# A change to a kernel

A Trainium2 kernel in raw Bass. Each change is traced through the code before it is run; then its result is given, and at the end why.

## The inputs

From the reference program:

~~~python
D_MODEL = 2048
BATCH = 1
SEQ = 128
DEPTH = 2
DEC_BATCH = 1
DEC_SEQ = 128
PAST_LEN = 128
GRID_W = 64
N_MIXERS = 2
NA_HEADS = 16
NA_HEAD_DIM = D_MODEL // NA_HEADS
NA_WIN_ROWS = 8
NA_WIN_COLS = 16
GLA_HEADS = 4
GLA_KEY_DIM = D_MODEL // 2
GLA_VAL_DIM = D_MODEL
GLA_DK = GLA_KEY_DIM // GLA_HEADS
GLA_DV = GLA_VAL_DIM // GLA_HEADS
GLA_GATE_RANK = 16
GLA_GATE_NORM = 16.0
GLA_CHUNK = 64
D_FF = 4 * D_MODEL
ROPE_THETA = 10000.0
EPS = 1e-6
ATTN_Q_BLOCK = 128
N_NA_LAYERS = (DEPTH + 1) // 2
N_GLA_LAYERS = DEPTH // 2
NEG_INF = -1e30
kernel_name = 'hybrid_natten_gla_diffusion_step'
_drawn_inputs = setup_inputs
def setup_inputs(seed: int = 0) -> dict:
    key = jax.random.key(seed)
    ks = jax.random.split(key, 24)
    nrm = lambda k, shape, s: jax.random.normal(k, shape, jnp.float32) * s
    d = D_MODEL
    return {
        'x_prompt': nrm(ks[0], (BATCH, SEQ, d), 1.0),
        'x_sample': nrm(ks[1], (DEC_BATCH, DEC_SEQ, d), 1.0),
        'cache_na_k': nrm(ks[2], (DEC_BATCH, N_NA_LAYERS, NA_HEADS, PAST_LEN, NA_HEAD_DIM), 1.0),
        'cache_na_v': nrm(ks[3], (DEC_BATCH, N_NA_LAYERS, NA_HEADS, PAST_LEN, NA_HEAD_DIM), 1.0),
        'state_gla': nrm(ks[4], (DEC_BATCH, N_GLA_LAYERS, 2, GLA_HEADS, GLA_DK, GLA_DV), 1.0),
        'c': nrm(ks[5], (DEC_BATCH, d), 1.0),
        'c_ctx': nrm(ks[6], (d,), 1.0),
        'w_ada': nrm(ks[7], (DEPTH, d, 6 * d), 0.5 * d ** -0.5),
        'b_ada': nrm(ks[8], (DEPTH, 6 * d), 0.01),
        'norm_g': 1.0 + nrm(ks[9], (DEPTH, 4, d), 0.01),
        'w_qkv_na': nrm(ks[10], (N_NA_LAYERS, d, 3 * d), d ** -0.5),
        'w_o_na': nrm(ks[11], (N_NA_LAYERS, d, d), d ** -0.5),
        'rpb_na': nrm(ks[12], (N_NA_LAYERS, NA_HEADS, 2 * NA_WIN_ROWS - 1, 2 * NA_WIN_COLS - 1), 0.1),
        'w_qkvg_gla': nrm(ks[13], (N_GLA_LAYERS, d, 2 * GLA_KEY_DIM + 2 * GLA_VAL_DIM), d ** -0.5),
        'w_a1_gla': nrm(ks[14], (N_GLA_LAYERS, 2, d, GLA_GATE_RANK), d ** -0.5),
        'w_a2_gla': nrm(ks[15], (N_GLA_LAYERS, 2, GLA_GATE_RANK, GLA_KEY_DIM), GLA_GATE_RANK ** -0.5),
        'b_a_gla': nrm(ks[16], (N_GLA_LAYERS, 2, GLA_KEY_DIM), 0.1),
        'g_head_gla': 1.0 + nrm(ks[17], (N_GLA_LAYERS, GLA_DV), 0.01),
        'w_o_gla': nrm(ks[18], (N_GLA_LAYERS, GLA_VAL_DIM, d), GLA_VAL_DIM ** -0.5),
        'w1_mlp': nrm(ks[19], (DEPTH, d, D_FF), d ** -0.5),
        'w2_mlp': nrm(ks[20], (DEPTH, D_FF, d), D_FF ** -0.5),
    }
def setup_inputs(seed=0):
    import zlib
    import numpy as np
    out = dict(_drawn_inputs(seed))
    spreads = {}
    factors = {'state_gla': 15.741,
     'norm_g': 3.66,
     'rpb_na': 4.019,
     'g_head_gla': 64.0,
     'cache_na_k': 8.0,
     'cache_na_v': 8.0}
    for name, (base, spread) in spreads.items():
        noise = np.random.default_rng([zlib.crc32(name.encode()), seed]).standard_normal(out[name].shape)
        drawn = base * np.exp(spread * noise) if base else spread * noise
        out[name] = __import__('jax').numpy.asarray(drawn.astype(out[name].dtype))
    for name, factor in factors.items():
        out[name] = (out[name] * factor).astype(out[name].dtype)
    return out
~~~

## The kernel

This version passes the check below. Parts that the changes do not touch are left out, as marked.

~~~python
import concourse.bass as bass
from concourse import mybir
from contextlib import ExitStack
import numpy as np
P = 128
D = 2048
KC = D // P
TOK = 128
T2 = 2 * TOK
FF = 4 * D
HID_GROUPS = FF // D
ADA = 6 * D
UNIT_ROWS = 1024
UKC = UNIT_ROWS // P
# ... lines 15 to 22 left out
GLA_H = 4
DK = 256
DV = 512
KEY = GLA_H * DK
# ... lines 27 to 31 left out
GATE_NORM = 16.0
NEG = -1e30
ADA_BLOCKS = ADA // P
def shape_tables():
# ... lines 36 to 47 left out
    after = [same & (s > t), same & (s < t)]
    gates = [m.astype(np.float32) / np.float32(GATE_NORM) for m in upto + after]
# ... lines 50 to 55 left out
    gla = np.concatenate(gates + [np.cos(ang).astype(np.float32), np.sin(ang).astype(np.float32)], axis=1)
    return base, window, gla
def build_program(nc, x_prompt, x_sample, cache_na_k, cache_na_v, state_gla, c, c_ctx, w_ada, b_ada, norm_g,
# ... lines 59 to 69 left out
    with ctx:
# ... lines 71 to 73 left out
        def sem(name):
            if name not in sems:
                sems[name] = ctx.enter_context(nc.semaphore(name))
            return sems[name]
# ... lines 78 to 82 left out
        TMP = sb("TMP", [P, 2 * KC * T2])
# ... lines 84 to 197 left out
        def attention_tensor(pe, ada_rows, ada_select):
# ... lines 199 to 202 left out
            def scores(i, first=False):
                pe.wait_ge(sem("qk_staged"), i + 1)
                pe.wait_ge(sem("kcache_staged"), i + 1)
                if not first:
# ... lines 207 to 237 left out
            def pair(i, last=False):
# ... lines 239 to 242 left out
                if not last:
# ... lines 244 to 251 left out
        def attention_scalar(act, ada_row):
            actv = nc.scalar.activation
            def turned_k(i):
                act.wait_ge(k_turned, i + 2)
                actv(KCT, TURN_B[:, 0:W], ACT.Copy).then_inc(sem("kct_ready"), 1)
                actv(NEWK[:, ds(i * W, W)], TURN_B[:, W:2 * W], ACT.Copy).then_inc(sem("newk_staged"), 1)
            def pair(i, last=False):
                act.wait_ge(sem("negmax_ready"), i + 1)
                for p in range(2):
                    actv(PROB[p][:, 0:P], SCORE_B[p][:, 0:P], ACT.Exp, bias=NEGMAX[:, 2 * p:2 * p + 1],
                         accum_out=ROWSUM[:, 2 * p:2 * p + 1])
                    end = actv(PROB[p][:, P:3 * P], SCORE_B[p][:, P:3 * P], ACT.Exp,
# ... lines 264 to 266 left out
                for p in range(2):
                    act.wait_ge(sem("probs_turned"), i * 2 + (p + 1))
                    actv(PROBT[p], PROBT_B[p][:, 0:3 * P], ACT.Copy).then_inc(sem("probt_ready"), 1)
                if not last:
# ... lines 271 to 278 left out
            for g in range(4):
                actv(HM[:, 4 * g:4 * g + 4, 0:T2], QK[:, 4 * g:4 * g + 4, :], ACT.Copy).then_inc(sem("o_hi"), 1)
        def attention_vector(dve, link, ada_mod):
# ... lines 282 to 284 left out
            def stage(i, first=False):
                if not first:
                    dve.wait_ge(sem("scores_done"), i * 2)
                ts(QS, QK[:, ds(i * 2, 2), :], NA_SCALE, None, ALU.mult)
                ts(KS, QK[:, ds(i * 2 + NA_H, 2), :], 1.0, None, ALU.mult).then_inc(sem("qk_staged"), 1)
            def pair(i, last=False):
# ... lines 291 to 302 left out
                if not last:
                    stage(i + 1)
# ... lines 305 to 316 left out
            stage(0, True)
# ... lines 318 to 320 left out
            for g in range(4):
                q = slice(4 * g, 4 * g + 4)
                dve.wait_ge(sem("o_hi"), g + 1)
                tt(HM[:, q, T2:2 * T2], QK[:, q, :], HM[:, q, 0:T2].bitcast(f32), ALU.subtract).then_inc(h_ready, 1)
        def attention_pool(pool):
            pool.wait_ge(bank_free, 4 + 2 * M_WO0)
            pool.dma_start(new_na_v[0, 0].rearrange("h t d -> t h d"),
                           VN[:, 0, :].rearrange("p (h d) -> p h d", h=NA_H)).then_inc(sem("newv_out"), 16)
            with pool.Fori(0, PAIRS) as i:
                pool.wait_ge(sem("kcache_in"), 16)
                pool.wait_ge(k_turned, i + 1)
                nc.gpsimd.tensor_copy(KCACHE, KCACHES[:, ds(i * W, W)]).then_inc(sem("kcache_staged"), 1)
                pool.wait_ge(sem("vcache_in"), 16)
                pool.wait_ge(pair_done, i + 1)
                nc.gpsimd.tensor_copy(VCACHE, VCACHES[:, ds(i * W, W)])
                nc.gpsimd.tensor_copy(VS, VN[:, :, ds(i * W, W)]).then_inc(sem("v_staged"), 1)
            pool.wait_ge(sem("newk_staged"), PAIRS)
            pool.dma_start(new_na_k[0, 0].rearrange("h t d -> t h d"),
                           NEWK.rearrange("p (h d) -> p h d", h=NA_H)).then_inc(sem("newk_out"), 16)
            pool.wait_ge(pair_done, 1 + PAIRS)
            pool.wait_ge(sem("newv_out"), 16)
            nc.gpsimd.memset(SCR[:, 2 * S4:3 * S4], 0.0).then_inc(y_zero, 1)
        QG = SCR[:, 0:S4 // 2].rearrange("p (s n) -> p s n", s=2)
        KG = SCR[:, S4 // 2:S4].rearrange("p (s n) -> p s n", s=2)
        QKG = SCR[:, 0:S4].rearrange("p (x s n) -> p x s n", x=2, s=2)
        VG = SCR[:, S4:2 * S4].rearrange("p (s n) -> p s n", s=2)
        GG = SCR[:, 2 * S4:3 * S4].rearrange("p (s n) -> p s n", s=2)
        A1 = SCR[:, 2 * S4:2 * S4 + KC * 64].rearrange("p (c n) -> p c n", c=KC)
        ROT = SCR[:, 2 * S4:3 * S4].rearrange("p (x r h n) -> p x r h n", x=2, r=4, h=2 * GLA_H)
        CUM_TAB = [CB[:, 0:P], CB[:, P:2 * P]]
        AFTER_TAB = [CB[:, 2 * P:3 * P], CB[:, 3 * P:4 * P]]
        COS = CB[:, 4 * P:5 * P].rearrange("p (h n) -> p h n", h=2)
        SIN = CB[:, 5 * P:6 * P].rearrange("p (h n) -> p h n", h=2)
        W2A = CB[0:64, 768:768 + KEY]
        LOWR = CB[0:64, 1792:2048]
        FREE_A = GLA_A[:, 2:4, :].rearrange("p a n -> p (a n)")
        FREE_B = GLA_B[:, 2:4, :].rearrange("p a n -> p (a n)")
        ST0 = FREE_A[:, 0:2048].rearrange("p (d j v) -> p d j v", d=2, j=2)
        FINAL = FREE_A[:, 2048:4096].rearrange("p (d j v) -> p d j v", d=2, j=2)
        ST1 = FREE_B[:, 0:2048].rearrange("p (d j v) -> p d j v", d=2, j=2)
        GHEAD = FREE_B[:, 2048:2560]
        W2H = FREE_B[0:64, 2560:2560 + 2 * DK]
        OSQ = FREE_B[:, 3072:3080]
        ORS = FREE_B[:, 3080:3088]
        DECAY = [FREE_B[:, 3088 + 8 * t:3096 + 8 * t].rearrange("p (d n j) -> p d n j", d=2, n=2) for t in range(2)]
        WAITED = FREE_B[:, 3104:3105]
        QKST = TMP[:, 0:512].rearrange("p (x n) -> p x n", x=2)
        QKTT = TMP[:, 512:1024].rearrange("p (x n) -> p x n", x=2)
        LOGA = TMP[:, 1024:1536]
        EZ, EG = TMP[:, 1536:2048], TMP[:, 2048:2560]
        EZG = TMP[:, 1536:2560]
        def by_stream(at):
            return [TMP[:, at + 512 * t:at + 512 * t + 512] for t in range(2)]
        QDEC, KDEC, KEND, VHEAD = by_stream(2560), by_stream(3584), by_stream(4608), by_stream(5632)
        ATT = TMP[:, 6656:6912].rearrange("p (d n) -> p d n", d=2)
        ATTSUM = TMP[:, 6912:7040]
        OJUNK = TMP[:, 7040:7552]
        ATT_B, O_B, CUM_B, AFTER_B = psum[0], psum[1], psum[2], psum[3]
        Z_B, QK_B = CUM_B, AFTER_B
        KV_B = psum[4:8]
        gla_saved = sem("gla_saved")
        final_free = sem("final_free")
        def gla_low_rank_tensor(pe):
            pe.wait_ge(sem("a1_in"), 32)
            for g in range(4):
                pe.wait_ge(mod_x, 4 * 2 + g + 1)
                pe.wait_ge(mod_xs, 4 * 2 + g + 1)
                for k in range(4 * g, 4 * g + 4):
                    end = nc.tensor.matmul(psum[7][0:64, 0:T2], A1[:, k, :], SQ[:, k, :], start=(k == 0),
                                           stop=(k == KC - 1))
            end.then_inc(sem("low_rank_done"), 1)
        def gla_low_rank_vector(dve):
            dve.wait_ge(sem("low_rank_done"), 1)
            dve.wait_ge(sem("low_rank_ones"), 1)
            for d in range(2):
                rows = slice(32 * d, 32 * d + RANK)
                end = nc.vector.tensor_copy(LOWR[rows, :], psum[7][rows, 0:T2])
            end.then_inc(sem("low_rank_ready"), 1)
        def gla_tensor(pe):
            mm, turn = nc.tensor.matmul, nc.tensor.transpose
# ... lines 401 to 412 stand in the diff
                        b = 2 * x + j
                        end = turn(QK_B[:, P * b:P * b + P], QKST[:, x, P * j:P * j + P], IDENT)
                end.then_inc(sem("gla_qk_turned"), 1)
            def gate_sums(i, t):
                pe.wait_ge(sem("gla_loga"), i * 2 + (t + 1))
                for d in range(2):
                    for j in range(2):
                        b = 2 * d + j
                        mm(CUM_B[:, P * b:P * b + P], LOGA[:, P * b:P * b + P], CUM_TAB[d], start=True, stop=True)
                pe.wait_ge(sem("gla_qkt"), i * 2 + (t + 1))
                for d in range(2):
                    end = mm(AFTER_B[:, DK * d:DK * d + DK], AFTER_TAB[d], LOGA[:, DK * d:DK * d + DK],
                             start=True, stop=True)
                end.then_inc(sem("gla_cum"), 1)
            def states(t, second, name):
                for j in range(2):
                    for d in range(2):
                        c = d if not second else 1 - d
                        rows = slice(CHUNK * c, CHUNK * c + CHUNK)
                        at = DK * d + P * j
                        e = mm(KV_B[2 * d + j][:, :], KEND[t][rows, at:at + P], VHEAD[t][rows, :], start=True,
                               stop=True)
                e.then_inc(sem(name), 1)
            def inner(i, t):
                pe.wait_ge(sem("gla_gated"), i * 2 + (t + 1))
                for d in range(2):
                    for j in range(2):
                        at = DK * d + P * j
                        end = mm(ATT_B[:, P * d:P * d + P], KDEC[t][:, at:at + P], QDEC[t][:, at:at + P],
                                 start=(j == 0), stop=(j == 1))
                end.then_inc(sem("gla_att"), 1)
                if t == 1:
                    pe.wait_ge(sem("gla_final"), i + 1)
                states(t, False, "gla_kv")
            def from_states(t, terms, last):
                for x, (c, d, j, st) in enumerate(terms):
                    rows = slice(CHUNK * c, CHUNK * c + CHUNK)
                    at = DK * d + P * j + CHUNK * c
                    end = mm(O_B[rows, :], QDEC[t][:, at:at + CHUNK], st[:, d, j, :], start=False,
                             stop=last and x >= len(terms) - 2)
                return end
            def outer_first(i, t):
                n = i * 2 + (t + 1)
                pe.wait_ge(sem("gla_att_ready"), n)
                pe.wait_ge(gla_saved, n)
                mm(O_B[:, :], ATTSUM, VHEAD[t], start=True, stop=False)
                if t == 1:
                    pe.wait_ge(sem("gla_st0_in"), i * 32 + 32)
                    from_states(t, [(d, d, j, ST0) for j in range(2) for d in range(2)], False)
                else:
                    pe.wait_ge(sem("gla_state"), n)
                    states(t, True, "gla_kv2")
            def outer_last(i, t):
# ... lines 466 to 485 stand in the diff
            head(GLA_H - 1, True)
            for g in range(4):
                pe.wait_ge(sem("gla_out_ready"), g + 1)
                if g >= 2:
                    pe.wait_ge(h_ready, 4 * 4 + g - 1)
                for k in range(4 * g, 4 * g + 4):
                    bank = MAIN[2 * (g % 2) + (k % 4) // 2]
                    for s in range(2):
                        at = T2 * (k % 2) + TOK * s
                        end = turn(bank[:, at:at + TOK], VG[:, s, P * k:P * k + P], IDENT)
                end.then_inc(sem("gla_out_turned"), 1)
            pe.wait_ge(h_ready, 4 * 5)
        def gla_scalar(act):
            actv = nc.scalar.activation
            def gates(i, t, first=False):
                n = i * 2 + (t + 1)
                act.wait_ge(sem("gla_z"), n)
                if not first:
                    act.wait_ge(sem("gla_sig_used"), i * 2 + t)
                actv(EZ, Z_B[:, :], ACT.Abs).then_inc(sem("gla_abs"), 1)
                actv(EG, GG[:, t, ds(i * DV, DV)], ACT.Exp, scale=-1.0)
                act.wait_ge(sem("gla_abs"), n)
# ... lines 508 to 518 stand in the diff
                actv(KDEC[t], CUM_B[:, :], ACT.Exp, scale=-1.0)
                actv(KEND[t], AFTER_B[:, :], ACT.Exp).then_inc(sem("gla_exps"), 1)
            def square_o(i, t):
# ... lines 522 to 535 stand in the diff
            head(GLA_H - 1, True)
            act.wait_ge(sem("gla_osq"), 2 * GLA_H)
            actv(ORS, OSQ, ACT.Sqrt, bias=EPSC[:, :], scale=1.0 / DV).then_inc(sem("gla_ostd"), 1)
            for g in range(4):
                act.wait_ge(sem("gla_out_turned"), g + 1)
                for b in range(2):
                    k = 4 * g + 2 * b
                    end = actv(HM[:, k:k + 2, 0:T2],
                               MAIN[2 * (g % 2) + b][:, :].rearrange("p (c t) -> p c t", c=2), ACT.Copy)
                end.then_inc(sem("gla_hi"), 1)
            act.wait_ge(sem("gla_final_out"), 32 * GLA_H)
        def gla_vector(dve, link):
            ts, tt, stt = nc.vector.tensor_scalar, nc.vector.tensor_tensor, nc.vector.scalar_tensor_tensor
            dve.sem_inc(gla_saved, 1)
            dve.wait_ge(bank_free, 4 + 2 * M_WO1)
# ... lines 551 to 558 stand in the diff
                    for d in range(2):
# ... lines 560 to 566 stand in the diff
                stt(LOGA, Z_B[:, :], 0.0, EZ, ALU.min, ALU.subtract).then_inc(sem("gla_loga"), 1)
            def gate(i, t):
                n = i * 2 + (t + 1)
                dve.wait_ge(sem("gla_exps"), n)
                for d in range(2):
                    for k in range(2):
                        c = k if d == 0 else 1 - k
                        at = CHUNK * c + (CHUNK - 1 if d == 0 else 0)
                        end = nc.vector.tensor_copy(
                            DECAY[t][:, d, k, :],
                            QDEC[t][:, DK * d:DK * d + DK].rearrange("p (j t) -> p j t", j=2)[:, :, at])
                end.then_inc(sem("gla_decay"), 1)
                both = lambda ap: ap.rearrange("p (d n) -> p d n", d=2)
                tt(both(KDEC[t]), both(KDEC[t]), QKTT[:, 1:2, :].broadcast_to([P, 2, DK]), ALU.mult)
                tt(both(KEND[t]), both(KEND[t]), QKST[:, 1:2, :].broadcast_to([P, 2, DK]), ALU.mult)
                dve.wait_ge(sem("gla_decay"), n)
                tt(both(QDEC[t]), both(QDEC[t]), QKTT[:, 0:1, :].broadcast_to([P, 2, DK]), ALU.mult).then_inc(
                    sem("gla_gated"), 1)
            def mask(i, t):
                n = i * 2 + (t + 1)
                dve.wait_ge(sem("gla_att"), n)
                nc.vector.memset(ATT, 0.0).then_inc(sem("gla_att_zero"), 1)
                dve.wait_ge(sem("gla_att_zero"), n)
                nc.vector.memset(WAITED, 0.0)
                for d in range(2):
                    end = nc.vector.copy_predicated(ATT[:, d, :], CUM_TAB[d].bitcast(u32),
                                                    ATT_B[:, P * d:P * d + P])
                end.then_inc(sem("gla_masked"), 1)
                dve.wait_ge(sem("gla_masked"), n)
                tt(ATTSUM, ATT[:, 0, :], ATT[:, 1, :], ALU.add).then_inc(sem("gla_att_ready"), 1)
            def middle_state(i, t):
                dve.wait_ge(sem("gla_kv"), i * 2 + (t + 1))
                if t == 1:
                    dve.wait_ge(sem("gla_st0_in"), i * 32 + 32)
                for j in range(2):
                    for d in range(2):
                        if t == 0:
                            end = ts(ST1[:, d, j, :], KV_B[2 * d + j][:, :], 1.0, None, ALU.mult)
                        else:
                            end = stt(ST1[:, d, j, :], ST0[:, d, j, :], DECAY[t][:, d, 0, j:j + 1],
                                      KV_B[2 * d + j][:, :], ALU.mult, ALU.add)
                end.then_inc(sem("gla_state"), 1)
            def final_state(i):
                dve.wait_ge(sem("gla_state"), i * 2 + 1)
                dve.wait_ge(sem("gla_kv2"), i + 1)
                dve.wait_ge(final_free, i + 1)
                for d in range(2):
                    for j in range(2):
                        end = stt(FINAL[:, d, j, :], ST1[:, d, j, :], DECAY[0][:, d, 1, j:j + 1],
                                  KV_B[2 * d + j][:, :], ALU.mult, ALU.add)
                end.then_inc(sem("gla_final"), 1)
            def save(i, t):
                dve.wait_ge(sem("gla_osq"), i * 2 + (t + 1))
# ... lines 620 to 644 stand in the diff
            dve.wait_ge(sem("gla_ostd"), 1)
            link(nc.vector.reciprocal(ORS, ORS))
            dve.wait_ge(sem("gla_gg"), 2 * GLA_H)
            for h in range(GLA_H):
                for t in range(2):
                    cols = slice(DV * h, DV * h + DV)
                    end = stt(VG[:, t, cols], VG[:, t, cols], ORS[:, 2 * h + t:2 * h + t + 1], GG[:, t, cols],
                              ALU.mult, ALU.mult)
                end.then_inc(sem("gla_out_ready"), 1)
            for g in range(4):
                dve.wait_ge(sem("gla_hi"), g + 1)
                for b in range(2):
                    k = 4 * g + 2 * b
                    end = tt(HM[:, k:k + 2, T2:2 * T2],
                             MAIN[2 * (g % 2) + b][:, :].rearrange("p (c t) -> p c t", c=2),
                             HM[:, k:k + 2, 0:T2].bitcast(f32), ALU.subtract)
                end.then_inc(h_ready, 1)
        def gla_pool(pool):
            tt = nc.gpsimd.tensor_tensor
            pool.sem_inc(final_free, 1)
            pool.wait_ge(hid_done, HID_GROUPS * KC + 2)
            pool.dma_start(CB[:, 0:768], t_gla).then_inc(sem("gla_in"), 16)
            nc.gpsimd.memset(CB[0:64, 768:2048], 1.0).then_inc(sem("low_rank_ones"), 1)
            pool.wait_ge(sem("low_rank_ones"), 1)
            for d in range(2):
                pool.dma_start(W2A[32 * d:32 * d + RANK, :], w_a2_gla[0, d]).then_inc(sem("gla_in"), 16)
                pool.dma_start(W2A[32 * d + RANK:32 * d + RANK + 1, :], b_a_gla[0, d:d + 1]).then_inc(
                    sem("gla_in"), 16)
            pool.wait_ge(x_ready, 8)
            nc.gpsimd.memset(A1, 0.0).then_inc(sem("a1_zero"), 1)
            pool.wait_ge(sem("a1_zero"), 1)
            for d in range(2):
                pool.dma_start(A1[:, :, 32 * d:32 * d + RANK],
                               w_a1_gla[0, d].rearrange("(c p) r -> p c r", p=P)).then_inc(sem("a1_in"), 16)
            pool.wait_ge(sem("gla_in"), 5 * 16)
            pool.wait_ge(sem("low_rank_done"), 1)
            pool.wait_ge(bank_free, 4 + 2 * (M_QKV1 + 2 * KEY // UC))
            for x in range(2):
                pairs = QKG[:, x, 1, :].rearrange("p (h b x n) -> p h b x n", h=GLA_H, b=2, x=2)
                for r, (a, tab) in enumerate(((0, COS), (1, SIN), (0, SIN), (1, COS))):
                    for b in range(2):
                        rot = ROT[:, x, r].rearrange("p (h b) n -> p h b n", b=2)
                        end = tt(rot[:, :, b, :], pairs[:, :, b, a, :],
                                 tab[:, b:b + 1, :].broadcast_to([P, GLA_H, DK // 4]), ALU.mult)
            end.then_inc(sem("rot_parts"), 1)
            pool.wait_ge(sem("rot_parts"), 1)
            for x in range(2):
                pairs = QKG[:, x, 1, :].rearrange("p (h x n) -> p h x n", x=2, n=DK // 4)
                tt(pairs[:, :, 0, :], ROT[:, x, 0], ROT[:, x, 1], ALU.subtract)
                end = tt(pairs[:, :, 1, :], ROT[:, x, 2], ROT[:, x, 3], ALU.add)
            end.then_inc(sem("rotated"), 1)
            def load_states(i):
                for d in range(2):
                    pool.dma_start(ST0[:, d, :, :], state_gla[0, 0, d, i].rearrange("(j p) v -> p j v", p=P))                         .then_inc(sem("gla_st0_in"), 16)
            pool.wait_ge(bank_free, 4 + 2 * M_WO1)
            pool.dma_start(GHEAD, g_head_gla[0:1, :].partition_broadcast(P)).then_inc(sem("ghead_in"), 16)
            load_states(0)
            pool.wait_ge(sem("ghead_in"), 16)
            for i in range(GLA_H):
                for t in range(2):
                    n = 2 * i + t + 1
                    g = GG[:, t, DV * i:DV * i + DV]
                    pool.wait_ge(sem("gla_sig"), n)
                    tt(g, g, EG, ALU.mult).then_inc(sem("gla_sig_used"), 1)
                    pool.wait_ge(sem("gla_sig_used"), n)
                    tt(g, g, GHEAD, ALU.mult).then_inc(sem("gla_gg"), 1)
                    if t == 1:
                        pool.wait_ge(sem("gla_final"), i + 1)
                        for d in range(2):
                            pool.dma_start(new_gla[0, 0, d, i].rearrange("(j p) v -> p j v", p=P),
                                           FINAL[:, d, :, :]).then_inc(sem("gla_final_out"), 16)
                        pool.wait_ge(sem("gla_final_out"), i * 32 + 32)
                        pool.sem_inc(final_free, 1)
                    if t == 1 and i + 1 < GLA_H:
                        pool.wait_ge(gla_saved, 2 * i + 3)
                        load_states(i + 1)
            pool.wait_ge(sem("gla_out_turned"), 4)
            nc.gpsimd.memset(SCR[:, 2 * S4:3 * S4], 0.0).then_inc(y_zero, 1)
        block = ctx.enter_context(nc.Block())
        @block.sync
        def _(sp):
            def load_slab(m, w, row, col):
                for u in range(2):
                    sp.wait_ge(lo_done, m * 2 + u + 1)
                    src = w[ds(row + u * UNIT_ROWS, UNIT_ROWS), ds(col, UC)].rearrange("(c p) n -> p c n", p=P)
                    sp.dma_start(RAW[:, u, :].rearrange("p (c n) -> p c n", c=UKC), src).then_inc(raw_in[u], 16)
            def load_ada(a, layer, col):
                for u in range(2):
                    sp.wait_ge(ada0_used if u == 0 else ada_done, a + 1)
                    src = w_ada[layer, u * UNIT_ROWS:(u + 1) * UNIT_ROWS, ds(col, UC)] \
                        .rearrange("(c p) n -> p c n", p=P)
                    sp.dma_start(ADW[:, u, :].rearrange("p (c n) -> p c n", c=UKC), src).then_inc(ada_in[u], 16)
            def stream(m, bodies, w, row, ada, a=0, layer=0, a_first=0):
                with sp.Fori(0, bodies) as i:
                    for s in range(2):
                        load_slab(i * 2 + (m + s), w, row, i * (2 * UC) + s * UC)
                        if s < ada:
                            load_ada(i * ada + (a + s), layer, i * (ada * UC) + (a + s - a_first) * UC)
            wq0 = w_qkv_na[0]
            def load_first(i, p):
                for u in range(2):
                    src = w_ada[0, u * UNIT_ROWS:(u + 1) * UNIT_ROWS, ds(i * (4 * UC) + p * UC, UC)] \
                        .rearrange("(c p) n -> p c n", p=P)
                    sp.dma_start(FIRST[p][:, u, :].rearrange("p (c n) -> p c n", c=UKC), src).then_inc(
                        first_in[p], 16)
            sp.dma_start(BASE[:, :], t_base).then_inc(sem("small_in"), 16)
            sp.dma_start(SMALL[:, 0, :], norm_g.rearrange("l j (c p) -> (l j c) p", p=P)).then_inc(
                sem("small_in"), 16)
            for layer in range(2):
                sp.dma_start(SMALL[0:ADA_BLOCKS, 1 + layer, :],
                              b_ada[layer].rearrange("(c p) -> c p", p=P)).then_inc(sem("small_in"), 16)
            sp.dma_start(SMALL[0:KC, 3, :], c_ctx.rearrange("(c p) -> c p", p=P)).then_inc(sem("small_in"), 16)
            sp.dma_start(SMALL[KC:2 * KC, 3, :], c[0].rearrange("(c p) -> c p", p=P)).then_inc(
                sem("small_in"), 16)
            for s, x in enumerate((x_prompt, x_sample)):
                sp.dma_start(XLD[:, s, :], x[0]).then_inc(sem("x_in"), 16)
            for p in range(4):
                load_first(0, p)
            load_slab(0, wq0, 0, 0)
            with sp.Fori(1, A_QKV0 // 4) as i:
                for p in range(4):
                    sp.wait_ge(ada_done, i * 4 + (p - 2))
                    load_first(i, p)
            load_slab(1, wq0, 0, UC)
            load_ada(A_QKV0, 0, A_QKV0 * UC)
            with sp.Fori(1, 3 * NB) as i:
                for s in range(2):
                    load_slab(i * 2 + s, wq0, 0, i * (2 * UC) + s * UC)
                    if s == 0:
                        load_ada(i + A_QKV0, 0, i * UC + A_QKV0 * UC)
            load_slab(M_WO0, w_o_na[0], 0, 0)
            def load_att_ada(i, x):
                for u in range(2):
                    src = w_ada[0, u * UNIT_ROWS:(u + 1) * UNIT_ROWS, ds(i * (2 * UC) + (A_ATT + x) * UC, UC)] \
                        .rearrange("(c p) n -> p c n", p=P)
                    sp.dma_start(FIRST[x][:, u, :].rearrange("p (c n) -> p c n", c=UKC), src).then_inc(
                        att_ada_in[x], 16)
            sp.wait_ge(ada_done, A_ATT + 1)
            load_att_ada(0, 0)
            sp.wait_ge(bank_free, 4 + 2 * M_WO0)
            for all_heads, src, name in ((KCACHES, cache_na_k, "kcache_in"), (VCACHES, cache_na_v, "vcache_in")):
                sp.dma_start(all_heads.rearrange("p (h d) -> p h d", h=NA_H),
                             src[0, 0].rearrange("h t d -> t h d")).then_inc(sem(name), 16)
            load_att_ada(0, 1)
            with sp.Fori(1, PAIRS) as i:
                for x in range(2):
                    sp.wait_ge(ada_done, i * 2 + (A_ATT + x))
                    load_att_ada(i, x)
            load_ada(A_WO0, 0, A_WO0 * UC)
            load_slab(M_WO0 + 1, w_o_na[0], 0, UC)
            with sp.Fori(1, NB) as i:
                for s in range(2):
                    load_slab(i * 2 + (M_WO0 + s), w_o_na[0], 0, i * (2 * UC) + s * UC)
                    if s == 0:
                        load_ada(i + A_WO0, 0, i * UC + A_WO0 * UC)
            def mlp(layer, m, a):
                with sp.Fori(0, HID_GROUPS) as g:
                    for half, w in ((0, w1_mlp[layer]), (1, w2_mlp[layer])):
                        with sp.Fori(0, NB) as i:
# ... lines 804 to 822 left out
        def _(pe):
# ... lines 824 to 828 left out
            def unit(m, s, u, body, quarter=None):
# ... lines 830 to 833 left out
                for b in range(2):
# ... lines 835 to 837 left out
                    for k in range(UKC):
                        if quarter and b == 0 and k % 4 == 0:
                            quarter(2 * u + k // 4)
                        first, last = u == 0 and k == 0, u == 1 and k == UKC - 1
                        end = body(bank, hi, lo, b, UKC * u + k, k, first, last)
# ... lines 843 to 846 left out
            def features_out(act):
                def body(bank, hi, lo, b, kc, k, first, last):
                    cols = slice(P * b, P * b + P)
                    mm(bank[:, 0:T2], hi[:, k, cols], act[:, kc, 0:T2], start=first, stop=False)
                    mm(bank[:, 0:T2], hi[:, k, cols], act[:, kc, T2:2 * T2], start=False, stop=False)
                    return mm(bank[:, 0:T2], lo[:, k, cols], act[:, kc, 0:T2], start=False, stop=last)
                return body
            def tokens_out(act):
                def body(bank, hi, lo, b, kc, k, first, last):
                    xh = act[:, kc, TOK * b:TOK * b + TOK]
                    xl = act[:, kc, T2 + TOK * b:T2 + TOK * b + TOK]
                    mm(bank[:, 0:UC], xh, hi[:, k, :], start=first, stop=False)
                    mm(bank[:, 0:UC], xh, lo[:, k, :], start=False, stop=False)
                    return mm(bank[:, 0:UC], xl, hi[:, k, :], start=False, stop=last)
# ... lines 861 to 864 left out
            def ada_rows(a, first=None):
                for u in range(2):
                    if first is None:
                        pe.wait_ge(ada_in[u], ada_loads(a))
                        w = ADW[:, u, :].rearrange("p (c n) -> p c n", c=UKC)
                    else:
                        arrived, i, p = first
# ... lines 872 to 979 left out
        def _(act):
            actv = nc.scalar.activation
            def split_hi(m, s):
                for u in range(2):
# ... lines 984 to 988 left out
                    actv(WHI[:, 2 * s + u, :], RAW[:, u, :], ACT.Copy).then_inc(hi_done, 1)
            def ada_row(a):
                act.wait_ge(ada_done, a + 2)
                actv(MROW[:, :], ROWB[:, 0:UC], ACT.Copy).then_inc(row_ready, 1)
            def square_hidden(k):
                for b in range(2):
                    act.wait_ge(relu_done, k + b + 1)
                    actv(RELU[:, b, :], RELU[:, b, :], ACT.Square).then_inc(square_done, 1)
# ... lines 997 to 1007 left out
            def norm_squares(r):
                for g in range(4):
                    if r:
                        act.wait_ge(x_ready, 4 * (r // 2 - 1) + g + 1)
                    actv(SQ[:, 4 * g:4 * g + 4, :], X[:, 4 * g:4 * g + 4, :], ACT.Square).then_inc(squares, 1)
                norm_std(r)
            def norm_std(r):
                act.wait_ge(sumsq, r + 1)
                actv(STD, NORMB[:, 0:T2], ACT.Sqrt, bias=EPSC[:, :], scale=1.0 / D).then_inc(std_ready, 1)
            def modulate(f, layer, j):
                shift = ADA_BLOCKS * layer + KC * j
                for g in range(4):
                    act.wait_ge(xn_ready, 4 * f + g + 1)
                    for k in range(4 * g, 4 * g + 4):
                        end = actv(SQ[:, k, 0:TOK], SQ[:, k, 0:TOK], ACT.Identity,
                                   bias=MODT[:, shift + k, 0:1], scale=GAIN[:, k, 0:1])
# ... lines 1024 to 1026 left out
                    actv(HM[:, 4 * g:4 * g + 4, 0:T2], SQ[:, 4 * g:4 * g + 4, :], ACT.Copy).then_inc(hm_hi, 1)
            act.wait_ge(sem("ones_set"), 3)
            act.wait_ge(sem("small_turned"), 1)
            actv(NGT[:, :], psum[7][:, 0:P], ACT.Copy).then_inc(sem("gains_ready"), 1)
            actv(BT[:, :], psum[7][:, P:P + 2 * ADA_BLOCKS], ACT.Copy).then_inc(sem("biases_ready"), 1)
            actv(CC, psum[7][:, P + 2 * ADA_BLOCKS:P + 2 * ADA_BLOCKS + 2 * KC], ACT.Copy).then_inc(
                sem("cond_copied"), 1)
            act.wait_ge(sem("cond_copied"), 1)
            actv(CE, CC, ACT.Exp, scale=-1.0).then_inc(sem("cond_exp"), 1)
            for q in range(8):
                s, c0 = q // 4, 4 * (q % 4)
                act.wait_ge(sem("x_turned"), q + 1)
                actv(X[:, c0:c0 + 4, TOK * s:TOK * s + TOK],
# ... lines 1040 to 1053 left out
            def mlp(layer, m, a, last):
                with act.Fori(0, HID_GROUPS - (1 if last else 0)) as g:
                    mlp_group(g, layer, m, a)
                if last:
                    mlp_group(HID_GROUPS - 1, layer, m, a, last)
            def mlp_group(g, layer, m, a, last=False):
                for half in range(2):
                    peel = last and half == 1
# ... lines 1062 to 1090 left out
            for q in range(8):
                act.wait_ge(sem("out_turned"), q + 1)
                actv(OUTS[:, q // 4, 512 * (q % 4):512 * (q % 4) + 512], MAIN[q % 4][:, :], ACT.Copy).then_inc(
                    sem("out_staged"), 1)
        @block.vector
        def _(dve):
# ... lines 1097 to 1134 left out
            def to_blocks(dst, first):
                return lambda i, s: lambda src, b: ts(
                    dst[:, ds(i * 4 + (first + 2 * s + b), 1), :].rearrange("p o t -> p (o t)"), src, 1.0, None,
# ... lines 1138 to 1169 left out
            def gain(layer, norm, mod, plus):
                first = ADA_BLOCKS * layer + KC * mod
                ng = NGT[:, (4 * layer + norm) * KC:(4 * layer + norm + 1) * KC]
                link(ts(GAIN[:, :, :], MODT[:, first:first + KC, :], plus, None, ALU.add))
# ... lines 1174 to 1237 left out
            def mlp(layer, m, a, last):
                with dve.Fori(0, HID_GROUPS - 1) as g:
                    mlp_group(g, layer, m, a)
                mlp_group(HID_GROUPS - 1, layer, m, a, True, last)
            def mlp_group(g, layer, m, a, complete=False, last=False):
                for half in range(2):
                    peel = last and half == 1
# ... lines 1245 to 1305 left out
        def _(pool):
# ... lines 1307 to 1340 left out
            pool.wait_ge(sem("gla_final_out"), 32 * GLA_H)
# ... lines 1342 to 1344 left out
_OUTS = [(1, TOK, D), (1, TOK, D), (1, 1, NA_H, TOK, DH), (1, 1, NA_H, TOK, DH), (1, 1, 2, GLA_H, DK, DV)]
# ... lines 1346 to 1362 left out
~~~

## The check

Each version is built for the chip and then run in the instruction-level simulator with its race detector on. The run must end, and the outputs must be finite and agree with the reference within bounds. A version can fail by a data race, a semaphore race, a deadlock, NaN or inf, wrong values, a read of memory that it has not written, or a refusal by the build. The simulator fills memory that was never written with NaN and refuses most reads of bytes that still belong to an earlier tile.

## Change 1, to the kernel above

~~~diff
--- before.py
+++ after.py
@@ -401,12 +401,13 @@
             pe.wait_ge(bank_free, 4 + 2 * M_WO1)
             pe.wait_ge(sem("low_rank_ready"), 1)
             pe.wait_ge(sem("gla_in"), 5 * 16)
-            def gates_and_turns(i, t, first=False):
+            def gates(i, t, first=False):
                 if not first:
                     pe.wait_ge(sem("gla_exps"), i * 2 + t)
                 if t == 0:
                     pe.wait_ge(sem("gla_w2_staged"), i + 1)
                 mm(Z_B[:, :], LOWR[:, TOK * t:TOK * t + TOK], W2H, start=True, stop=True).then_inc(sem("gla_z"), 1)
+            def turns(i, t):
                 pe.wait_ge(sem("gla_staged"), i * 2 + (t + 1))
                 for x in range(2):
                     for j in range(2):
@@ -466,20 +467,26 @@
                 pe.wait_ge(sem("gla_state"), i * 2 + (t + 1))
                 from_states(t, [(1 - d, d, j, ST1) for j in range(2) for d in range(2)], True).then_inc(
                     sem("gla_o"), 1)
-            gates_and_turns(0, 0, True)
+            gates(0, 0, True)
+            turns(0, 0)
             gate_sums(0, 0)
+            gates(0, 1)
             def head(i, last=False):
-                gates_and_turns(i, 1)
+                turns(i, 1)
                 inner(i, 0)
+                gate_sums(i, 1)
                 outer_first(i, 0)
-                gate_sums(i, 1)
+                if not last:
+                    gates(i + 1, 0)
                 outer_last(i, 0)
                 if not last:
-                    gates_and_turns(i + 1, 0)
+                    turns(i + 1, 0)
                 inner(i, 1)
+                if not last:
+                    gate_sums(i + 1, 0)
                 outer_first(i, 1)
                 if not last:
-                    gate_sums(i + 1, 0)
+                    gates(i + 1, 1)
                 outer_last(i, 1)
             with pe.Fori(0, GLA_H - 1) as i:
                 head(i)
@@ -508,11 +515,12 @@
                 actv(EZ, EZ, ACT.Exp, scale=-1.0).then_inc(sem("gla_absexp"), 1)
                 act.wait_ge(sem("gla_absexp"), n)
                 actv(EZG, EZG, ACT.Ln, bias=ONEC[:, :]).then_inc(sem("gla_ln"), 1)
-                act.wait_ge(sem("gla_qk_turned"), n)
+                act.wait_ge(sem("gla_ln"), n)
+                actv(EG, EG, ACT.Exp, scale=-1.0).then_inc(sem("gla_sig"), 1)
+            def turned_qk(i, t):
+                act.wait_ge(sem("gla_qk_turned"), i * 2 + (t + 1))
                 actv(QKTT[:, 0, :], QK_B[:, 0:DK], ACT.Copy, scale=GLA_SCALE)
                 actv(QKTT[:, 1, :], QK_B[:, DK:2 * DK], ACT.Copy).then_inc(sem("gla_qkt"), 1)
-                act.wait_ge(sem("gla_ln"), n)
-                actv(EG, EG, ACT.Exp, scale=-1.0).then_inc(sem("gla_sig"), 1)
             def decays(i, t):
                 act.wait_ge(sem("gla_cum"), i * 2 + (t + 1))
                 actv(QDEC[t], CUM_B[:, :], ACT.Exp)
@@ -522,14 +530,19 @@
                 act.wait_ge(sem("gla_o"), i * 2 + (t + 1))
                 actv(OJUNK, O_B[:, :], ACT.Square, accum_out=OSQ[:, ds(i * 2 + t, 1)]).then_inc(sem("gla_osq"), 1)
             gates(0, 0, True)
+            turned_qk(0, 0)
             decays(0, 0)
+            gates(0, 1)
             def head(i, last=False):
-                gates(i, 1)
+                turned_qk(i, 1)
                 decays(i, 1)
+                if not last:
+                    gates(i + 1, 0)
                 square_o(i, 0)
                 if not last:
-                    gates(i + 1, 0)
+                    turned_qk(i + 1, 0)
                     decays(i + 1, 0)
+                    gates(i + 1, 1)
                 square_o(i, 1)
             with act.Fori(0, GLA_H - 1) as i:
                 head(i)
@@ -551,8 +564,6 @@
             dve.wait_ge(sem("gla_in"), 5 * 16)
             link(nc.vector.memset(W2H, 0.0))
             def stage(i, t, first=False):
-                if not first:
-                    dve.wait_ge(sem("gla_gated"), i * 2 + t)
                 if t == 0:
                     if not first:
                         dve.wait_ge(sem("gla_z"), i * 2)
@@ -560,7 +571,10 @@
                         rows = slice(32 * d, 32 * d + RANK + 1)
                         end = ts(W2H[rows, DK * d:DK * d + DK], W2A[rows, ds(i * DK, DK)], 1.0, None, ALU.mult)
                     end.then_inc(sem("gla_w2_staged"), 1)
+                if not first:
+                    dve.wait_ge(sem("gla_gated"), i * 2 + t)
                 ts(QKST, QKG[:, :, t, ds(i * DK, DK)], 1.0, None, ALU.mult).then_inc(sem("gla_staged"), 1)
+            def stage_v(i, t):
                 ts(VHEAD[t], VG[:, t, ds(i * DV, DV)], 1.0, None, ALU.mult)
             def log_gates(i, t):
                 dve.wait_ge(sem("gla_ln"), i * 2 + (t + 1))
@@ -620,25 +634,32 @@
                 nc.vector.memset(WAITED, 0.0)
                 ts(VG[:, t, ds(i * DV, DV)], O_B[:, :], 1.0, None, ALU.mult).then_inc(gla_saved, 1)
             stage(0, 0, True)
+            stage_v(0, 0)
             log_gates(0, 0)
             gate(0, 0)
+            stage(0, 1)
+            stage_v(0, 1)
             def head(i, last=False):
-                stage(i, 1)
                 mask(i, 0)
                 log_gates(i, 1)
                 middle_state(i, 0)
                 gate(i, 1)
+                if not last:
+                    stage(i + 1, 0)
                 final_state(i)
                 save(i, 0)
                 if not last:
-                    stage(i + 1, 0)
+                    stage_v(i + 1, 0)
                 mask(i, 1)
                 if not last:
                     log_gates(i + 1, 0)
                 middle_state(i, 1)
                 if not last:
                     gate(i + 1, 0)
+                    stage(i + 1, 1)
                 save(i, 1)
+                if not last:
+                    stage_v(i + 1, 1)
             with dve.Fori(0, GLA_H - 1) as i:
                 head(i)
             head(GLA_H - 1, True)
~~~

### Trace

1. The hunks in order.
   - PE: `gates_and_turns` is split into `gates` (bank 2 as `Z_B`, `gla_exps`, `gla_w2_staged`, `gla_z`) and `turns` (bank 3 as `QK_B`, `gla_staged`, `gla_qk_turned`).
   - PE order: `gates(0, 1)` moves to the prologue, `gates(i + 1, t)` moves ahead of each `outer_last`, and both `gate_sums` move ahead of the `outer_first` calls.
   - ACT: the QKTT copies become `turned_qk`. The order becomes turned_qk(i,1), decays(i,1), gates(i+1,0), square_o(i,0), turned_qk(i+1,0), decays(i+1,0), gates(i+1,1), square_o(i,1).
   - DVE: in `stage` the `gla_gated` wait moves below the W2H writes, and the VHEAD copy becomes `stage_v`. Stages move earlier, and `stage_v` follows the saves.
   - Pool is unchanged.

2. Bank 2, shared by Z_B and CUM_B. PE `gates(0, 1)` waits for `gla_exps` 1. ACT raises that on the KEND activation, after its CUM_B and AFTER_B reads. For a middle trip, `gates(i + 1, 0)` waits for 2i+2 and `gates(i + 1, 1)` for 2i+3, and each follows the matching gate sums. In the other direction, gate_sums(i,1) waits for `gla_loga` 2i+2, which DVE attaches to its read of `Z_B`. That read follows `gla_ln`, hence the ACT Abs read. Both directions are ordered.

3. Bank 3, shared by QK_B and AFTER_B. turns(i,1) comes after PE has passed `gla_exps` 2i+1, and turns(i+1,0) after 2i+2. The AFTER_B matmuls wait for `gla_qkt`, raised by ACT's second copy of QK_B. No conflict is left here.

4. QKST and QKTT. Could stage(i,1) overwrite QKST before its readers finish? The line `dve.wait_ge(sem("gla_gated"), i * 2 + t)` still precedes the QKST write. gate(i,0) waits for `gla_exps`, which ACT raises only after turned_qk(i,0) has waited for the PE turns. ACT's next QKTT write waits for `gla_qk_turned`, which descends from `gla_staged` and so from `gla_gated`. Closed.

5. W2H is now written before the gated wait. Its reader is the Z matmul. stage(i+1,0) waits for `gla_z` at (i+1)*2 = 2i+2, so gates(i,1) has finished reading. The next reader waits for `gla_w2_staged` i+2. The value 2i+3 cannot come first, because that matmul needs the new staging. The order stands.

6. VHEAD. stage_v(i+1,0) follows save(i,0), whose wait on `gla_osq` 2i+1 descends from `gla_o` 2i+1. PE has by then finished outer_first, states and outer_last for t=0. stage_v(i+1,1) likewise follows save(i,1). Publication is through `gla_gated`: every `stage_v` precedes the `gate` of the same (i,t) on DVE, and PE reads VHEAD only after that gated value. The VectorE queue is strict FIFO, and the increment sits on a later DVE instruction with further vector work in between.

7. Decay buffers. decays(i+1,0) rewrites QDEC[0], KDEC[0] and KEND[0] after `gla_cum` 2i+3. That increment sits on a PE matmul issued after outer_last(i,0). The Trainium skill's TensorE page states that matmuls start and end in program order, so the old reads are over. t=1 is the same, with gate_sums(i,1) after outer_last(i-1,1). EZ is rewritten only after `gla_z` n, which descends through `gla_exps` and `gla_cum` n-1 from `gla_loga` n-1. LOGA follows the same chain.

8. KV_B and ATT_B. inner(i,0) waits for `gla_gated` 2i+1, after DVE's middle_state(i-1,1). The second states wait for `gla_state`, and inner(i,1) waits for `gla_final` i+1. ATT_B is rewritten in inner(i,1) after `gla_gated` 2i+2, later than mask(i,0) on DVE. O_B waits for `gla_saved`. These accesses remain ordered.

9. Does any engine now wait for something behind itself? First the start, i=0. ACT gates(0,1) needs `gla_sig_used` 1. Pool raises it at n=1 after `gla_sig` 1, from gates(0,0). It passes. ACT gates(1,0), ahead of square_o(0,0), needs `gla_sig_used` 2. Pool raises it at i=0, t=1, before its `gla_final` wait. It passes.

10. Next, ACT gates(1,1), ahead of square_o(0,1). Its guard is `act.wait_ge(sem("gla_sig_used"), i * 2 + t)` with i=1, t=1, so the value is 3. Pool increments this semaphore once per (i,t) on `tt(g, g, EG, ALU.mult)`, so 3 needs Pool's i=1, t=0 trip. Before that trip, at i=0, t=1, Pool executes `pool.wait_ge(gla_saved, 2 * i + 3)`, which is `gla_saved` >= 3.

11. `gla_saved` starts with `dve.sem_inc(gla_saved, 1)`. save(0,0) makes it 2 and save(0,1) makes it 3. save(0,1) first runs `dve.wait_ge(sem("gla_osq"), i * 2 + (t + 1))`, which is 2. `gla_osq` is raised by `square_o` alone: square_o(0,0) gives 1 and square_o(0,1) gives 2. In the new ACT order square_o(0,1) stands after gates(1,1).

12. The cycle is therefore ACT at gates(1,1) waiting for `gla_sig_used` 3, Pool waiting for `gla_saved` 3, DVE in save(0,1) waiting for `gla_osq` 2, and the increment for that queued on ACT behind the blocked wait. Could ACT run square_o early? The wait sits in ACT's own stream, and the queue is strict FIFO. In the old order gates(1,1) belonged to the next head, after square_o(0,1), so the cycle was absent.

13. Is the cycle reached, or does something stop earlier? final_state(0) needs `gla_kv2` 1, from outer_first(0,0), whose needs are `gla_att_ready` 1, `gla_saved` 1 and `gla_state` 1, all earlier on DVE. PE gates(1,0) needs `gla_w2_staged` 2, issued before final_state(0). gate(1,0) needs `gla_exps` 3, from decays(1,0), ahead of gates(1,1). PE gates(1,1) needs `gla_exps` 3 and supplies `gla_z` 4. All are reachable. PE then runs outer_last(0,1), raises `gla_o` 2, and stops in gate_sums(1,1) at `gla_loga` 4, since DVE is stuck.

14. The last trip (i=3) is never reached. New operands are only re-ordered calls of existing instructions, so legality and space are unchanged. Lines left out in the DVE and ACT openings do not contain the waits of the cycle, all of which are printed.

15. The printed buffers and banks keep their ordering. The four-link cycle of steps 10 to 12 occurs on every schedule, in the first head trip. The forecast is a deadlock among ACT, Pool and DVE, with PE stalled behind them.

Verdict before the run: it deadlocks (chance of passing: 3 in 100).

### Result

The version deadlocked.

~~~text
DeadlockException: Deadlock detected!
simulate(): machine quiescent with 31 timeline(s) still parked — deadlock:
  Core 0: ACT waits for PL, PL waits for DVE, DVE waits for ACT.
  The program has branches, so an instruction said to be still to come may never run.
  Core 0: ACT is stuck at I-4504 (Activation, kernel.py:512): gla_sig_used (Sem198) is 2 and must be >= 3. PL I-7698 (TensorTensor, kernel.py:729) would add 1, but comes 2 instructions after I-7695, where PL is stuck; 5 more instructions would add to it.
  Core 0
~~~

## Trying a fix

Steps 10 to 12 found it: ACT (kernel.py:512) has `gla_sig_used` 2, needs 3; the missing `tt` stands behind Pool's `gla_saved` wait. Pool must release EG before waiting to refill ST0. Mending Pool keeps ACT's early gates(i + 1, 1). The message is cut after "Core 0".

~~~diff
--- before.py
+++ after.py
@@ -737,7 +737,7 @@
                         pool.wait_ge(sem("gla_final_out"), i * 32 + 32)
                         pool.sem_inc(final_free, 1)
-                    if t == 1 and i + 1 < GLA_H:
-                        pool.wait_ge(gla_saved, 2 * i + 3)
-                        load_states(i + 1)
+                    if t == 0 and i > 0:
+                        pool.wait_ge(gla_saved, 2 * i + 1)
+                        load_states(i)
             pool.wait_ge(sem("gla_out_turned"), 4)
             nc.gpsimd.memset(SCR[:, 2 * S4:3 * S4], 0.0).then_inc(y_zero, 1)
~~~

Pool at i=1, t=0 now raises `gla_sig_used` 3 before waiting for `gla_saved` 3, so ACT passes gates(1,1) and reaches square_o(0,1). The ST0 load keeps its guard value. The risk is that the later load starves its readers, middle_state(i,1) and outer_first(i,1). Their load needs only `gla_sig` 2i+1 and save(i-1,1), which precede them, so no new cycle appears. A race in the reordered stages, hidden so far, remains possible. Chance of passing: 87 in 100.

The patched version passed the check.

The run confirms that ACT's early gates(i + 1, 1) can stay; the patched version was not run on a chip. The patch cures the fault and gives up some lead of the ST0 load, now behind two more Pool products. "Pool must release EG" is too strong: placing gates(i + 1, 1) after square_o(i, 1) on ACT also breaks the cycle. "needs only" is false: Pool's waits on `gla_final` and `gla_final_out` also come first.

## Why change 1 failed

Deciding rule, from the code and the message: a wait must not depend on an increment queued behind itself on the same engine. Pool's wait before the ST0 load also stands in the passing kernel. There ACT issued the square of each head's second stream before the next head's gates for that stream, which kept the cycle open. A chip would hang too, since the debugging page of the Trainium skill names unsatisfiable semaphore waits as a cause of hangs (not run).

The trace in hindsight. Steps 10 to 12 decided it, and they hold. The first result settles that the cycle of step 12 is met, as step 13 argued, with nothing failing earlier. PE's exact stopping point in step 13 is not in the printed part of the message. Step 14 judged openings that are left out, but the cycle uses only printed lines. Step 15 calls the cycle four-link; it has three waits, one each on ACT, Pool and DVE, as the message reports. The patched version passed with the reordered stages of PE, ACT and DVE untouched, so the check found no second fault behind the deadlock.

To carry over. When a change moves one engine's stage ahead of a signal that the same engine raises, follow that stage's waits through every other engine, including an unchanged one such as Pool here, and check that none leads back to the signal it was moved ahead of.
